# A change to a kernel

A Trainium2 kernel in raw Bass. Each change is traced through the code before it is run; then its result is given, and at the end why.

## The inputs

From the reference program:

~~~python
D_MODEL = 1024
BATCH = 1
SEQ = 512
DEPTH = 2
DEC_BATCH = 1
DEC_SEQ = 32
PAST_LEN = 128
CHUNK = 64
N_MIXERS = 2
N_POOL_LAYERS = (DEPTH + 1) // 2
N_ATTN_LAYERS = DEPTH // 2
POOL_WINDOWS = (2, 4, 8, 16)
N_POOL_GROUPS = 4
POOL_GROUP = D_MODEL // N_POOL_GROUPS
POOL_HIST = max(POOL_WINDOWS) - 1
N_HEADS = 16
HEAD_DIM = D_MODEL // N_HEADS
LEFT_CHUNKS = 8
BAND_CHUNKS = LEFT_CHUNKS + 1
REL_MAX = 256
N_REL = CHUNK + REL_MAX
N_GROUPS = 4
EXPERTS_PER_GROUP = 8
N_EXPERTS = N_GROUPS * EXPERTS_PER_GROUP
TOP_K = 2
D_EXPERT = D_MODEL // 2
MOE_BLOCK = 128
EPS = 1e-6
kernel_name = "streaming_pool_bandattn_hmoe"
f32 = jnp.float32
_drawn_inputs = setup_inputs
def setup_inputs(seed: int = 0) -> dict:
    key = jax.random.key(seed)
    ks = jax.random.split(key, 24)
    def nrm(k, shape, scale):
        return scale * jax.random.normal(k, shape, f32)
    kv_keep = min(LEFT_CHUNKS * CHUNK, PAST_LEN)
    return {
        "x_prompt": nrm(ks[0], (BATCH, SEQ, D_MODEL), 1.0),
        "x_sample": nrm(ks[1], (DEC_BATCH, DEC_SEQ, D_MODEL), 1.0),
        "cache_pool": nrm(ks[2], (N_POOL_LAYERS, DEC_BATCH, POOL_HIST, D_MODEL), 1.0),
        "cache_k": nrm(ks[3], (N_ATTN_LAYERS, DEC_BATCH, kv_keep, N_HEADS, HEAD_DIM), 1.0),
        "cache_v": nrm(ks[4], (N_ATTN_LAYERS, DEC_BATCH, kv_keep, N_HEADS, HEAD_DIM), 1.0),
        "norm_mix": 1.0 + nrm(ks[5], (DEPTH, D_MODEL), 0.02),
        "norm_ffn": 1.0 + nrm(ks[6], (DEPTH, D_MODEL), 0.02),
        "pool_w": nrm(ks[7], (N_POOL_LAYERS, N_POOL_GROUPS, POOL_GROUP, POOL_GROUP), POOL_GROUP ** -0.5),
        "pool_scale": 0.3 + nrm(ks[8], (N_POOL_LAYERS, D_MODEL), 0.05),
        "attn_w_qkv": nrm(ks[9], (N_ATTN_LAYERS, D_MODEL, 3 * D_MODEL), D_MODEL ** -0.5),
        "attn_w_o": nrm(ks[10], (N_ATTN_LAYERS, D_MODEL, D_MODEL), D_MODEL ** -0.5),
        "attn_q_gain": 1.0 + nrm(ks[11], (N_ATTN_LAYERS, HEAD_DIM), 0.02),
        "attn_k_gain": 1.0 + nrm(ks[12], (N_ATTN_LAYERS, HEAD_DIM), 0.02),
        "attn_rel_bias": nrm(ks[13], (N_ATTN_LAYERS, N_HEADS, N_REL), 0.1),
        "moe_w_r1": nrm(ks[14], (DEPTH, D_MODEL, N_GROUPS), D_MODEL ** -0.5),
        "moe_b_r1": nrm(ks[15], (DEPTH, N_GROUPS), 0.01),
        "moe_w_r2": nrm(ks[16], (DEPTH, N_GROUPS, D_MODEL, EXPERTS_PER_GROUP), D_MODEL ** -0.5),
        "moe_b_r2": nrm(ks[17], (DEPTH, N_GROUPS, EXPERTS_PER_GROUP), 0.01),
        "moe_w_gate": nrm(ks[18], (DEPTH, N_EXPERTS, D_MODEL, D_EXPERT), D_MODEL ** -0.5),
        "moe_w_up": nrm(ks[19], (DEPTH, N_EXPERTS, D_MODEL, D_EXPERT), D_MODEL ** -0.5),
        "moe_w_down": nrm(ks[20], (DEPTH, N_EXPERTS, D_EXPERT, D_MODEL), D_EXPERT ** -0.5),
    }
def setup_inputs(seed=0):
    import zlib
    import numpy as np
    out = dict(_drawn_inputs(seed))
    spreads = {}
    factors = {'attn_q_gain': 6.623, 'attn_k_gain': 3.13, 'moe_b_r1': 3.589, 'attn_rel_bias': 2.718}
    for name, (base, spread) in spreads.items():
        noise = np.random.default_rng([zlib.crc32(name.encode()), seed]).standard_normal(out[name].shape)
        drawn = base * np.exp(spread * noise) if base else spread * noise
        out[name] = __import__('jax').numpy.asarray(drawn.astype(out[name].dtype))
    for name, factor in factors.items():
        out[name] = (out[name] * factor).astype(out[name].dtype)
    return out
~~~

## The kernel

This version passes the check below. Parts that the changes do not touch are left out, as marked.

~~~python
from contextlib import ExitStack
import numpy as np
import concourse.bass as bass
from concourse import mybir
P = 128
F32 = mybir.dt.float32
F32R = mybir.dt.float32r
I32 = mybir.dt.int32
ALU = mybir.AluOpType
ACT = mybir.ActivationFunctionType
AX = mybir.AxisListType
EPS = 1e-6
POOL_WINDOWS = (2, 4, 8, 16)
HIST = max(POOL_WINDOWS) - 1
HALO = 16
BLK = 64
NEG = -1e30
PAD = 4096.0
CHUNK = 64
REL_MAX = 256
def shape_constants(T, NT, NB, NEXP, EPG, NG):
    cols, parts = {}, []
    SS = T - (NT - 1) * P
    def put(name, a):
        a = np.asarray(a, np.float32)
        if a.ndim == 1:
            a = np.broadcast_to(a, (P, a.size))
        a = a.reshape(P, -1)
        at = sum(x.shape[1] for x in parts)
# ... lines 30 to 39 stand in the diff
    for g, w in enumerate(POOL_WINDOWS):
        inside = (d >= 0) & (d < w)
        bands += [inside / np.float32(w) - np.eye(P),
# ... lines 43 to 55 left out
    slot = np.arange(BLK)
# ... lines 57 to 64 left out
def encoder(nc, A, O, cols):
    S, D = A["x_prompt"].shape[1:]
    SS = A["x_sample"].shape[1]
    T = S + SS
    NT = -(-T // P)
    ROWS = [P] * (NT - 1) + [SS]
    assert S == (NT - 1) * P and SS == 32 and T == S + SS
    KT = D // P
    NH, HD = A["cache_k"].shape[3:]
    PAIRS = NH // 2
    KEEP = A["cache_k"].shape[2]
    L, NEXP, _, FE = A["moe_w_gate"].shape
    FT = FE // P
    NG = A["moe_w_r1"].shape[2]
    EPG = A["moe_w_r2"].shape[3]
    NR = NG + NEXP
    OVF = (2 * T - 1) // BLK
    NB = NEXP + OVF
# ... lines 83 to 85 left out
    SLOTS = 3
    QUARTERS = 4
    SLOT = KT * 512
# ... lines 89 to 94 left out
    with ctx:
        def sb(name, shape, dt=F32):
            return ctx.enter_context(nc.sbuf_tensor(name, shape, dt))
        def sem(name):
            return ctx.enter_context(nc.semaphore(name))
        def per_layer(name):
            return [sem(f"{name}_{l}") for l in range(L)]
        ring = sb("ring", [P, SLOTS, SLOT])
        pair_at = -(-nc.sbuf_base // 32) * 32
        pair = sb("pair", [P, 2, SLOT])
# ... lines 105 to 110 stand in the diff
        hT_hi = nc.alloc_sbuf_tensor_at("hT_hi", [P, KT, S], F32R, offset=third_at)
        hT_lo = nc.alloc_sbuf_tensor_at("hT_lo", [P, KT, S], F32R, offset=third_at + 4 * KT * S)
# ... lines 113 to 121 stand in the diff
        rstd = sb("rstd", [P, 4, NT])
        spare = sb("spare", [P, 2])
        idx_gather = sb("idx_gather", [BLK, NB], I32)
        idx_scatter = sb("idx_scatter", [BLK, NB], I32)
        slot_gate = sb("slot_gate", [BLK, NB])
        ovf_expert = sb("ovf_expert", [1, OVF], I32)
        ovf_count = sb("ovf_count", [1, 1], I32)
        gcol = [sb(f"gcol{u}", [BLK, 1], I32) for u in range(2)]
        scol = [sb(f"scol{u}", [BLK, 1], I32) for u in range(2)]
        ps = ctx.enter_context(nc.psum_tensor("ps", [P, 8, 512], F32))
        def const(name, rows=P):
            at, n = cols[name]
            return cst[0:rows, at:at + n]
        ident = const("ident")
# ... lines 136 to 144 left out
        at = NT * D
        BUFFERS = 3
        gate_slots = [ring[:, 0, :], pair[:, 0, :], third_pair[:, 0, 0:SLOT]]
        up_slots = [ring[:, 1, :], pair[:, 1, :], third_pair[:, 1, 0:SLOT]]
# ... lines 149 to 159 left out
            "p (c n) -> p c n", c=2 * len(POOL_WINDOWS))
        y_tmp = qk_flat[:, 3 * D + 2 * PW * len(POOL_WINDOWS):4 * D + 2 * PW * len(POOL_WINDOWS)]
# ... lines 162 to 167 stand in the diff
            flat = nat[:, :] if where == "nat" else qk_flat
            a = flat[:, taken[where]:taken[where] + n]
            taken[where] += n
            assert taken[where] <= (NT * D if where == "nat" else 2 * KT * T), where
            names = "abcd"[:len(shape)]
# ... lines 173 to 178 stand in the diff
            r[name] = scratch("nat", NT)
        for name in ("gate", "exp", "step", "slot", "blk", "away"):
# ... lines 181 to 197 stand in the diff
        LOGIT_COLS = 104
        rw_all = sb("rw", [P, KT * NR + LOGIT_COLS - NR])
# ... lines 200 to 222 left out
        HEADS_A_GROUP = P // SS
# ... lines 224 to 235 left out
        consts_in = sem("consts_in")
# ... lines 237 to 243 left out
        gate_in = [sem(f"gate_in{s}") for s in range(BUFFERS)]
        up_in = [sem(f"up_in{s}") for s in range(BUFFERS)]
# ... lines 246 to 257 left out
        rows_out = sem("rows_out")
# ... lines 259 to 265 left out
        route_exp_in = sem("route_exp_in")
        route_exp = sem("route_exp")
# ... lines 268 to 274 stand in the diff
        scol_set = per_layer("scol_set")
        gathered = [[sem(f"gathered{l}_{u}") for u in range(2)] for l in range(L)]
# ... lines 277 to 282 left out
        gu_ps = sem("gu_ps")
# ... lines 284 to 311 left out
        k_out = [sem(f"k_out{i}") for i in range(NT)]
        v_out = sem("v_out")
# ... lines 314 to 321 left out
        s_ps = sem("s_ps")
# ... lines 323 to 334 left out
        wg = A["moe_w_gate"].rearrange("l e (p k) f -> (l e) p (k f)", k=KT)
        wu = A["moe_w_up"].rearrange("l e (p k) f -> (l e) p (k f)", k=KT)
# ... lines 337 to 349 left out
        def f32(a):
            return a.bitcast(F32)
# ... lines 352 to 359 left out
        XT_BANK, GU_BANK, HT_BANK, Y_BANK = 0, 1, 2, 3
        S_BANK, PT_BANK, OT_BANK, WO_BANK = 0, 4, 6, 7
# ... lines 362 to 368 stand in the diff
        OT_GROUP = 4
# ... lines 370 to 382 left out
        LAG = 3
        def products_at(t):
            slot = t - PAIRS - LAG
# ... lines 386 to 394 left out
        def stat(t, k, n=1):
            at = 8 * (t % 4) + k
# ... lines 397 to 408 left out
        def _(sp):
# ... lines 410 to 416 left out
            sp.dma_start(band_w, A["pool_w"][0].rearrange("g (k p) n -> p (g k) n", p=P)).then_inc(pool_maps_in, 16)
            load_x(2)
            sp.dma_start(pool_scale, A["pool_scale"][0:1, :].broadcast_to((P, D))).then_inc(pool_scale_in, 16)
            load_x(3)
            load_x(4)
            sp.dma_start(pool_h[SS:SS + HIST, NT - 1, :], A["cache_pool"][0, 0]).then_inc(hist_in, 16)
            def weights(w, e):
                return w[bass.ds(e, 1)].rearrange("e p n -> (e p) n")
            def load_gate(l, b, s):
                sp.dma_start(gate_slots[s], weights(wg, b + l * NEXP)).then_inc(gate_in[s], 16)
            def load_up(l, b, s):
                sp.dma_start(up_slots[s], weights(wu, b + l * NEXP)).then_inc(up_in[s], 16)
            def load_down(l, b, s):
                sp.dma_start(down_slots[s], weights(wd, b + l * NEXP)).then_inc(down_in[s], 16)
            def load_rows(l):
                sp.wait_ge(rows_scattered, l + 1)
                for i in range(NT):
# ... lines 434 to 436 left out
                    sp.dma_start(yc[i % len(yc)][0:n, :], yb_dram[l][2 * i * P:2 * (i * P + n), :].rearrange(
# ... lines 438 to 443 stand in the diff
                load_down(l, 0, 0)
                if l == 0:
                    load_gate(l, 1, 1)
                    load_up(l, 1, 1)
                    sp.wait_ge(hT_ps, NT)
# ... lines 449 to 455 stand in the diff
                    sp.wait_ge(xn_stored[l], 16 * NT)
# ... lines 457 to 468 stand in the diff
                    load_up(l, b, s % BUFFERS)
                    sp.wait_ge(y_ps, turn * BUFFERS + (l * NEXP + s - 3))
                    load_down(l, b - 1, (s - 1) % BUFFERS)
# ... lines 472 to 478 left out
                with sp.If(n_ovf > 0):
                    sp.wait_ge(y_ps, l * NEXP + NEXP)
                    with sp.Fori(0, n_ovf) as j:
                        e = sp.value_load(ovf_expert[0:1, bass.ds(j, 1)], min_val=0, max_val=NEXP - 1)
                        sp.dma_start(gate_slots[0], weights(wg, e + l * NEXP)).then_inc(o_piece_in[l], 16)
                        sp.dma_start(up_slots[0], weights(wu, e + l * NEXP)).then_inc(o_piece_in[l], 16)
                        sp.dma_start(down_slots[0], weights(wd, e + l * NEXP)).then_inc(o_piece_in[l], 16)
                        sp.wait_ge(o_pe[l], j * 4 + 4)
                        sp.sem_inc(wait_carrier, 1)
                if l == 0:
                    for j in range(QKV_PIECES):
                        if j < 2:
                            sp.wait_ge(gu_ps, NEXP - 1)
# ... lines 492 to 497 left out
                        to = ring[:, j % SLOTS, :].rearrange("p (k e) -> p k e", k=KT)
                        sp.dma_start(to, wqkv[:, :, j * 512:(j + 1) * 512]).then_inc(piece_in[j % SLOTS], 16)
                    sp.wait_ge(quarters_used, QUARTERS * QKV_PIECES)
                    for k in range(KT):
                        sp.wait_ge(s_ps, k + 2)
# ... lines 503 to 508 stand in the diff
                pool.dma_start(rw_groups, A["moe_w_r1"][l].rearrange("(p k) g -> p (k g)", k=KT)).then_inc(router_in[l], 16)
                for g in range(NG):
                    pool.dma_start(rw_experts[:, g, :],
                                   A["moe_w_r2"][l, g].rearrange("(p k) e -> p (k e)", k=KT)).then_inc(router_in[l], 16)
                pool.dma_start(r["bias"][:, 0:NG], A["moe_b_r1"][l:l + 1, :].broadcast_to((P, NG))).then_inc(router_in[l], 16)
                pool.dma_start(r["bias"][:, NG:NR], A["moe_b_r2"][l:l + 1].rearrange("o g e -> o (g e)").broadcast_to((P, NEXP))).then_inc(router_in[l], 16)
            def gather(l, j, v, half, stage):
                if stage >= 2:
                    pool.wait_ge(gathered[l][v], half * 16)
                if stage == 2:
                    pool.wait_ge(table_sb, l + 1)
                if stage >= 2:
                    pool.tensor_copy(gcol[v][:, :], idx_gather[:, bass.ds(j, 1)]).then_inc(gcol_set[l], 1)
                    pool.wait_ge(xT_ps[l], j - 1)
                pool.wait_ge(gcol_set[l], j + 1)
                pool.sem_inc(wait_carrier, 1)
                pool.indirect_dma_start(
                    out=xg[v], out_offset=None, in_=xn_dram[l],
                    in_offset=bass.IndirectOffsetOnAxis(ap=gcol[v][:, :], axis=0),
                    bounds_check=XROWS - 1, oob_is_err=False).then_inc(gathered[l][v], 16)
# ... lines 529 to 540 left out
            def experts(l):
# ... lines 542 to 559 left out
                with pool.If(n_ovf > 0):
# ... lines 561 to 564 left out
                    with pool.Fori(0, n_ovf) as j:
                        pool.tensor_copy(gcol[0][:, :], idx_gather[:, bass.ds(j + NEXP, 1)]).then_inc(o_col[l], 1)
                        pool.tensor_copy(scol[0][:, :], idx_scatter[:, bass.ds(j + NEXP, 1)]).then_inc(o_col[l], 1)
# ... lines 568 to 584 left out
            def pack_router(l):
                pool.wait_ge(router_in[l], 16 * (NG + 3))
                pool.tensor_copy(rw[:, :, 0:NG], rw_groups.rearrange("p (k g) -> p k g", k=KT))
# ... lines 588 to 593 stand in the diff
            pack_router(0)
            experts(0)
# ... lines 596 to 598 left out
            for m in range(units):
                j, i = divmod(m, NT)
                n = ROWS[i]
                if m == 0:
                    pool.wait_ge(qk_gain_in, 32)
                    pool.tensor_scalar(qk_gain[:, 0, :], qk_gain[:, 0, :], float(HD) ** -0.5, None,
                                       ALU.mult).then_inc(gain_scaled, 1)
# ... lines 606 to 609 left out
                pool.tensor_tensor(v, v, g, ALU.mult).then_inc(q_gained, 1)
# ... lines 611 to 640 left out
            pool.dma_start(v_cache, A["cache_v"][0, 0].rearrange("t h d -> t (h d)")).then_inc(v_cache_in, 16)
# ... lines 642 to 646 left out
            for u in range(BIASES, PAIRS * TILES):
                load_bias(u)
# ... lines 649 to 658 stand in the diff
            def link(ins):
                own[0] += 1
                ins.then_inc(act_own, 1)
                act.wait_ge(act_own, own[0])
            def root_mean_square(ph, i, out):
                n = ROWS[i]
                link(act.activation(out, x[0:n, i, :], ACT.Square, accum_out=ssq[0:n, ph, i:i + 1]))
                act.activation(std[0:n, ph, i:i + 1], ssq[0:n, ph, i:i + 1], ACT.Sqrt,
                               bias=const("eps", n), scale=1.0 / D).then_inc(std_ready, 1)
            def split_att(j, quarters=range(QUARTERS)):
                for q in quarters:
                    act.wait_ge(piece_in[j % SLOTS], 16 * (j // SLOTS + 1))
                    if j == 0:
                        act.wait_ge(gu_ps, NEXP)
# ... lines 673 to 749 left out
            def hidT_out(l, b):
                act.wait_ge(hidT_ps[l], b + 1)
                act.activation(hidT[:, :], ps[:, HT_BANK, 0:FT * BLK], ACT.Copy).then_inc(hidT_sb[l], 1)
# ... lines 753 to 757 left out
            def experts(l):
                xT_out(l, 0, 0)
                def body(b, par, half, stage):
# ... lines 761 to 764 left out
                    act.wait_ge(gu_ps, b + (l * NEXP + 1))
# ... lines 766 to 768 left out
                    if stage < NEXP - 1:
                        xT_out(l, b + 1, 1 - par)
                blocks(act, body)
# ... lines 772 to 777 stand in the diff
                        act.wait_ge(o_pe[l], j * 4 + 1)
                        act.activation(xT[:, 0, :], ps[:, XT_BANK, :], ACT.Copy).then_inc(o_act[l], 1)
# ... lines 780 to 782 left out
                        act.activation(hidT[:, :], ps[:, HT_BANK, 0:FT * BLK], ACT.Copy).then_inc(o_act[l], 1)
# ... lines 784 to 788 left out
            for k in range(2):
                src = A["attn_q_gain" if k == 0 else "attn_k_gain"]
                act.dma_start(qk_gain[:, k, :], src[0:1, :].broadcast_to((P, HD))).then_inc(qk_gain_in, 16)
# ... lines 792 to 864 left out
            def weights(t):
                n = unit_keys(t)
                for hd in range(unit_heads(t)):
                    act.wait_ge(s_biased, heads_through(t - 1) + hd + 1)
                    p = p_sb[t % 4][hd][:, 0:n]
                    act.activation(p, p, ACT.Exp, scale=-1.0, bias=stat(t, hd),
                                   accum_out=stat(t, 2 + hd)).then_inc(p_ready, 1)
            def pT_out(t):
# ... lines 873 to 875 left out
                to = pT_sb[t % 2][0]
# ... lines 877 to 934 left out
        def _(dve):
            own = [0]
            def link(ins):
                own[0] += 1
                ins.then_inc(dve_own, 1)
                dve.wait_ge(dve_own, own[0])
# ... lines 941 to 996 left out
            def bc(a, shape, axis):
                return a.unsqueeze(axis).broadcast_to(shape)
            def route(l):
# ... lines 1000 to 1047 left out
                for k in range(2):
                    a4 = r[f"a{k}"].unsqueeze(2).broadcast_to((P, NT, NG, EPG))
# ... lines 1050 to 1083 stand in the diff
                link(V.reduce_sum(r["step"], ts, AX.X))
                link(V.scalar_tensor_tensor(out=r["blk"], in0=off, scalar=float(NEXP - 1), in1=r["step"],
                                            op0=ALU.add, op1=ALU.add))
                V.scalar_tensor_tensor(out=r["slot"], in0=r["step"], scalar=-float(BLK), in1=pos,
                                       op0=ALU.mult, op1=ALU.add)
                link(V.tensor_tensor(r["away"], r["exp"], r["blk"], ALU.subtract))
# ... lines 1090 to 1126 stand in the diff
                    dve.wait_ge(scattered[l][v], half * 16)
                V.tensor_copy(yb[v][:, 0:512], ps[0:BLK, Y_BANK, :]).then_inc(y_lo[l], 1)
            def gated(j):
                return V.scalar_tensor_tensor(out=hidden, in0=silu, scalar=slot_gate[:, bass.ds(j, 1)],
                                              in1=ps[0:BLK, GU_BANK, :], op0=ALU.mult, op1=ALU.mult)
            def experts(l):
                def body(b, par, half, stage):
# ... lines 1134 to 1140 stand in the diff
                y_out(l, NEXP - 2, 0, NEXP // 2 - 1, NEXP - 2)
                y_out(l, NEXP - 1, 1, NEXP // 2 - 1, NEXP - 1)
                n_ovf = dve.value_load(ovf_count[0:1, 0:1], min_val=0, max_val=OVF)
# ... lines 1144 to 1149 left out
            def combine(l, i):
                n = ROWS[i]
                rows = yc[i % len(yc)]
                dve.wait_ge(yc_in[i], 16 * (l + 1))
                link(V.tensor_tensor(rows[0:n, 0:D], rows[0:n, 0:D], rows[0:n, D:2 * D], ALU.add))
                V.tensor_tensor(x[0:n, i, :], x[0:n, i, :], rows[0:n, 0:D], ALU.add).then_inc(x_done[l], 1)
# ... lines 1156 to 1266 left out
        def _(pe):
            mm = nc.tensor.matmul
            def keep_busy(n, bank, rows, cols):
                for _ in range(n):
                    mm(ps[:, bank, :], rows, cols, start=True, stop=True, skip_group_check=True)
# ... lines 1272 to 1275 left out
            def transposes(ph, i):
                n = ROWS[i]
                at = turn(ph, i)
                pe.wait_ge(h_ready, ph * NT + at + 1)
                behind = 1 if ph == 2 else 2
                if at >= behind:
                    pe.wait_ge(hT_hi_sb, (ph - 1) * NT + at - behind + 1)
                    pe.wait_ge(hT_sb, (ph - 1) * NT + at - behind + 1)
                b = transposed_bank(ph, i)
                row = rows_h[0:n, i, :] if ph == 2 else route_row(i)
                src = row.rearrange("p (c k) -> p k c", k=KT)
                for k in range(KT):
                    last = nc.tensor.transpose(ps[:, b + k // 4, 128 * (k % 4):128 * (k % 4) + n],
                                               src[:, k, :], ident[0:n, 0:n])
                last.then_inc(hT_ps, 1)
# ... lines 1291 to 1297 stand in the diff
                pe.wait_ge(h_ready, i + 1)
                if i >= 2:
# ... lines 1300 to 1305 left out
                for c in range(KT):
                    g = c * P // PW
                    at = slice(c * P, (c + 1) * P)
                    out = ps[:, 2 * (i % 2) + c // 4, 128 * (c % 4):128 * (c % 4) + n]
                    if i == NT - 1:
                        rows = SS + HIST
# ... lines 1312 to 1338 left out
            def route(l):
                ph = 1 + 2 * l
                def logits(i):
# ... lines 1342 to 1344 left out
                    bank, at = LOGIT_BANKS[l] + (i == NT - 1), i % (NT - 1) * LOGIT_COLS
# ... lines 1346 to 1368 left out
                    logits(NT - 1)
# ... lines 1370 to 1399 stand in the diff
                    last = mm(ps[0:BLK, GU_BANK, :], rows, up[:, at], start=(k == 0), stop=(k == KT - 1))
                return last
            def down(slot):
                for k in range(FT):
                    rows = hidT[:, k * BLK:(k + 1) * BLK]
                    at = k * D
# ... lines 1406 to 1413 left out
            def experts(l):
# ... lines 1415 to 1428 left out
                def body(b, par, half, s, turn, stage):
                    if stage:
                        transpose_hidden(b - 1, stage - 1)
# ... lines 1432 to 1450 stand in the diff
                with pe.Fori(0, turns) as it:
                    for b in range(BLOCKS_PEELED, BLOCKS_PEELED + SIX):
                        body(it * SIX + b, b % 2, it * BUFFERS + b // 2, b % BUFFERS, it * 2 + b // BUFFERS, BLOCKS_PEELED)
# ... lines 1454 to 1458 left out
                with pe.If(n_ovf > 0):
                    pe.wait_ge(y_lo[l], NEXP)
                    pe.wait_ge(y_hi[l], NEXP)
                    with pe.Fori(0, n_ovf) as j:
# ... lines 1463 to 1468 left out
                        gate_up(0, gate_slots[0], up_slots[0]).then_inc(o_pe[l], 1)
# ... lines 1470 to 1492 left out
            def token_quarter(m, i, q):
                n = ROWS[i]
                for kk in range(KT // QUARTERS):
                    k = q * KT // QUARTERS + kk
                    at = slice(kk * 512, (kk + 1) * 512)
# ... lines 1498 to 1500 left out
            def sample_quarter(m, q):
                for kk in range(KT // QUARTERS):
                    k = q * KT // QUARTERS + kk
                    at = slice(kk * 512, (kk + 1) * 512)
                    rows = hT_sample[:, k, :]
# ... lines 1506 to 1578 left out
            def scores(t):
# ... lines 1580 to 1584 left out
                if t < PROMPT_UNITS:
                    i, pr = unit(t)
                    n = unit_keys(t)
                    for first in range(0, n, 256):
                        at = slice(first, min(n, first + 256))
                        for hd in range(2):
                            rows = slice(HD * hd, HD * (hd + 1))
                            last = mm(ps[:, bank + hd, at], qT[rows, pr, tok(i)], kT[rows, pr, at], start=True, stop=True)
                else:
                    for a in range(HEADS_A_GROUP):
                        h = (t - PROMPT_UNITS) * HEADS_A_GROUP + a
                        rows = slice(HD * (h % 2), HD * (h % 2 + 1))
# ... lines 1597 to 1615 left out
            def values(t):
                pe.wait_ge(pT_first, t + 1)
                if t < PROMPT_UNITS:
# ... lines 1619 to 1622 left out
                    at = pr % OT_GROUP * P
# ... lines 1624 to 1645 left out
            def sample_product(hf):
# ... lines 1647 to 1650 left out
                for k in range(KT):
                    at = k % HEADS_A_GROUP * SS
# ... lines 1653 to 1693 left out
def kernel(**inputs):
# ... lines 1695 to 1706 left out
    B, S, D = inputs["x_prompt"].shape
    SS = inputs["x_sample"].shape[1]
    T = S + SS
    NEXP = inputs["moe_w_gate"].shape[1]
    NG, _, EPG = inputs["moe_w_r2"].shape[1:]
# ... lines 1712 to 1714 left out
    consts, bands, cols = shape_constants(T, -(-T // P), NEXP + (2 * T - 1) // BLK, NEXP, EPG, NG)
    give("consts", consts)
    give("bands", bands)
    NH, HD = inputs["cache_k"].shape[3:]
# ... lines 1719 to 1725 left out
~~~

## The check

Each version is built for the chip and then run in the instruction-level simulator with its race detector on. The run must end, and the outputs must be finite and agree with the reference within bounds. A version can fail by a data race, a semaphore race, a deadlock, NaN or inf, wrong values, a read of memory that it has not written, or a refusal by the build. The simulator fills memory that was never written with NaN and refuses most reads of bytes that still belong to an earlier tile.

## Change 1, to the kernel above

~~~diff
--- before.py
+++ after.py
@@ -30,10 +30,10 @@
         cols[name] = (at, a.shape[1])
         parts.append(a)
     p = np.arange(P)
+    put("before", p[:, None] < p[None, :])
+    put("ones", np.ones((P, P)))
     put("ident", np.eye(P))
     put("flip", np.eye(P)[::-1])
-    put("before", p[:, None] < p[None, :])
-    put("ones", np.ones((P, P)))
     put("fold", p[:, None] % SS == np.arange(SS)[None, :])
     d = p[None, :] - p[:, None]
     bands = []
@@ -105,6 +105,7 @@
         w_hi = nc.alloc_sbuf_tensor_at("w_hi", [P, QUARTERS, QUART], F32R, offset=pair_at)
         w_lo = nc.alloc_sbuf_tensor_at("w_lo", [P, QUARTERS, QUART], F32R, offset=pair_at + 4 * SLOT)
         x = sb("x", [P, NT, D])
+        nat_at = -(-nc.sbuf_base // 32) * 32
         nat = sb("nat", [P, NT * D])
         third_at = -(-nc.sbuf_base // 32) * 32
         third_pair = sb("third_pair", [P, 2, KT * T])
@@ -113,9 +114,12 @@
         hT_sample = nc.alloc_sbuf_tensor_at("hT_sample", [P, KT, 2 * SS], F32R, offset=third_at + 8 * KT * S)
         xT = sb("xT", [P, 2, KT * BLK])
         hidT = sb("hidT", [P, FT * BLK])
+        qk_at = -(-nc.sbuf_base // 32) * 32
         qk = sb("qk", [P, 2, KT * T])
         gain = sb("gain", [P, D])
+        cst_at = -(-nc.sbuf_base // 32) * 32
         cst = sb("cst", [P, A["consts"].shape[1]])
+        counting = nc.alloc_sbuf_tensor_at("counting", [P, 2, P], F32R, offset=cst_at + 4 * cols["before"][0])
         qk_gain = sb("qk_gain", [P, 2, HD])
         ssq = sb("ssq", [P, 4, NT])
         std = sb("std", [P, 4, NT])
@@ -162,6 +166,7 @@
         dT_at = 4 * D + 2 * PW * len(POOL_WINDOWS)
         dT = [qk_flat[:, dT_at + u * D:dT_at + (u + 1) * D].rearrange("p (c t) -> p c t", c=KT) for u in range(2)]
         assert dT_at + 2 * D <= 2 * KT * T
+        FIRST = 2
         taken = {"nat": 2 * D, "qk": route_at}
         def scratch(where, *shape):
             n = int(np.prod(shape))
@@ -173,6 +178,12 @@
             if len(shape) > 1:
                 a = a.rearrange(f"p ({' '.join(names)}) -> p {' '.join(names)}", **dict(zip(names, shape)))
             return a
+        def rounded(name, where, *shape):
+            at = taken[where] = -(-taken[where] // 8) * 8
+            scratch(where, *shape)
+            base = nat_at if where == "nat" else qk_at
+            t = nc.alloc_sbuf_tensor_at(name, [P, *shape], F32R, offset=base + 4 * at)
+            return t[(slice(None),) * (len(shape) + 1)]
         PT = 2 * NT
         r = {}
         for name in ("m1", "s1", "pg", "kk", "ma", "mb", "dg", "eg", "den", "rden"):
@@ -181,17 +192,18 @@
             r[name] = scratch("nat", PT)
         r["pos_off"] = scratch("nat", 2, PT)
         r["A"] = scratch("nat", 2, NT, NEXP)
-        r["Vt"] = scratch("nat", 2, NT, NB)
-        r["Vr"] = scratch("nat", 2, NT, 2, NB)
+        r["first"] = rounded("first_rows", "nat", 2 * NT, FIRST)
+        r["Vg"] = scratch("nat", 2, NT, NB)
         r["logit"] = scratch("nat", NT, NR)
         for name in ("d1", "e1", "eq1", "oh1"):
             r[name] = scratch("nat", NT, NG)
         for name in ("l2", "l2b", "eq2", "a0", "a1"):
             r[name] = scratch("nat", NT, EPG)
-        r["M"] = scratch("nat", NT, NEXP)
+        r["M"] = rounded("chosen_rows", "nat", NT, NEXP)
         for name in ("extra", "incl", "offs"):
             r[name] = scratch("nat", NEXP)
-        r["S"] = scratch("qk", PT, BLK)
+        r["S"] = rounded("slot_rows", "qk", PT, BLK)
+        r["Vi"] = rounded("index_rows", "qk", 2, NT, 2, NB)
         r["tmp"] = scratch("qk", max(2 * PT * NEXP, NEXP * STEPS, OVF * NEXP))
         r["tmp2"] = scratch("qk", max(PT * NB, OVF * NEXP))
         r["bias"] = sb("router_bias", [P, NR])[:, :]
@@ -268,7 +280,10 @@
         chosen = sem("chosen")
         ranks_ps = sem("ranks_ps")
         slots_ready = sem("slots_ready")
-        tokens_ps = sem("tokens_ps")
+        index_ps = sem("index_ps")
+        first_ps = sem("first_ps")
+        half_gu_ps = sem("half_gu_ps")
+        halves_in = sem("halves_in")
         table_ps = sem("table_ps")
         table_sb = sem("table_sb")
         gcol_set = per_layer("gcol_set")
@@ -362,7 +377,8 @@
         WO_SAMPLE_BANKS = (7, 5)
         RAW_BANKS, QKT_BANK = 6, 6
         QK_TILES = [(0, 1), (2, 3), (4,)]
-        LOGIT_BANKS, TOKENS_BANK, TABLE_BANK = (6, 4), 1, 3
+        LOGIT_BANKS, INDEX_BANK, TABLE_BANK = (6, 4), 2, 3
+        FIRST_BANK, SPARE_BANK = 5, 4
         TILES = NT - 1
         PROMPT_UNITS = PAIRS * TILES
         UNITS = PROMPT_UNITS + GROUPS
@@ -438,6 +454,8 @@
                         "(t k) d -> t (k d)", k=2)).then_inc(yc_in[i], 16)
             for l in range(L):
                 if l == 1:
+                    sp.wait_ge(s_ps, UNITS)
+                    load_down(1, 1, 1)
                     sp.wait_ge(oT_sb, OT_ALL)
                 load_gate(l, 0, 0)
                 load_up(l, 0, 0)
@@ -449,7 +467,6 @@
                     sp.wait_ge(xn_stored[l], 16 * NT)
                     load_down(l, 1, 1)
                 else:
-                    load_down(l, 1, 1)
                     sp.wait_ge(att_y, 2 * NT)
                     load_gate(l, 1, 1)
                     load_up(l, 1, 1)
@@ -457,12 +474,16 @@
                 sp.wait_ge(logit_ps, 2 * (l + 1))
                 load_gate(l, 2, 2)
                 load_up(l, 2, 2)
+                sp.wait_ge(half_gu_ps, l + 1)
+                for to, w in ((gate_slots[0], wg), (up_slots[0], wu)):
+                    sp.dma_start(to[:, 0:SLOT // 2], weights(w, 3 + l * NEXP)[:, 0:SLOT // 2]).then_inc(halves_in, 16)
+                sp.wait_ge(gu_ps, l * NEXP + 1)
+                sp.dma_start(gate_slots[0][:, SLOT // 2:SLOT],
+                             weights(wg, 3 + l * NEXP)[:, SLOT // 2:SLOT]).then_inc(gate_in[0], 16)
+                sp.dma_start(up_slots[0][:, SLOT // 2:SLOT],
+                             weights(wu, 3 + l * NEXP)[:, SLOT // 2:SLOT]).then_inc(up_in[0], 16)
                 sp.wait_ge(table_sb, l + 1)
-                sp.wait_ge(gathered[l][0], 16)
                 load_down(l, 2, 2)
-                sp.wait_ge(gu_ps, l * NEXP + 1)
-                load_gate(l, 3, 0)
-                load_up(l, 3, 0)
                 def body(b, turn, s):
                     sp.wait_ge(gu_ps, turn * BUFFERS + (l * NEXP + s - 2))
                     load_gate(l, b, s % BUFFERS)
@@ -503,6 +524,10 @@
                         sp.dma_start(wo_all[:, k, :], wo[:, k, :]).then_inc(wo_in, 16)
                 else:
                     load_rows(1)
+            sp.wait_ge(v_out, 16 * 2 * NT)
+            for i in range(NT):
+                sp.wait_ge(k_out[i], 32)
+            sp.wait_ge(rows_out, 32 + 16 * NT)
         @block.gpsimd
         def _(pool):
             def load_router(l):
@@ -588,6 +613,9 @@
                 pool.tensor_copy(rw[:, :, NG:NR].rearrange("p k (g e) -> p g k e", g=NG),
                                  rw_experts.rearrange("p g (k e) -> p g k e", k=KT)).then_inc(rw_set, 1)
             pool.memset(rw_all[:, KT * NR:], 0.0)
+            pool.wait_ge(consts_in, 16)
+            pool.tensor_copy(counting[:, 0, :], const("before"))
+            pool.tensor_copy(counting[:, 1, :], const("ones"))
             pool.wait_ge(x_in[NT - 1], 16)
             pool.wait_ge(delta_ps, 1)
             load_router(0)
@@ -649,10 +677,6 @@
                 hide_later_chunk(u - 1)
             hide_later_chunk(PAIRS * TILES - 1)
             experts(1)
-            pool.wait_ge(rows_out, 32 + 16 * NT)
-            pool.wait_ge(v_out, 16 * 2 * NT)
-            for i in range(NT):
-                pool.wait_ge(k_out[i], 32)
         @block.scalar
         def _(act):
             own = [0]
@@ -772,6 +796,7 @@
                 y_out(l, NEXP - 2, 0, NEXP // 2 - 1, NEXP - 2)
                 hidT_out(l, NEXP - 1)
                 y_out(l, NEXP - 1, 1, NEXP // 2 - 1, NEXP - 1)
+                act.wait_ge(table_sb, l + 1)
                 n_ovf = act.value_load(ovf_count[0:1, 0:1], min_val=0, max_val=OVF)
                 with act.If(n_ovf > 0):
                     with act.Fori(0, n_ovf) as j:
@@ -1050,34 +1075,37 @@
                     ins = V.tensor_tensor(r["A"][:, k, :, :].rearrange("p i (g e) -> p i g e", g=NG), a4, oh4, ALU.mult)
                 link(ins)
                 V.tensor_tensor(r["M"], r["A"][:, 0, :, :], r["A"][:, 1, :, :], ALU.add).then_inc(chosen, 1)
+                token = const("token").unsqueeze(1).broadcast_to((P, 2, NT))
+                V.tensor_tensor(r["first"].rearrange("p (k i) b -> p k i b", k=2), r["A"][:, :, :, 0:FIRST],
+                                bc(token, (P, 2, NT, FIRST), 3), ALU.mult)
                 chosen_rows = r["A"].rearrange("p k i e -> p (k i) e")
                 sp = (P, PT, NEXP)
                 tmp = r["tmp"][:, 0:2 * PT * NEXP].rearrange("p (v m e) -> p v m e", v=2, e=NEXP)
                 link(V.tensor_tensor(tmp[:, 0, :, :], chosen_rows, bc(const("iota_expert"), sp, 1), ALU.mult))
                 link(V.reduce_sum(r["exp"], tmp[:, 0, :, :], AX.X))
-                dve.wait_ge(route_exp, l * 2 + 2)
-                link(V.reduce_sum(r["s1"], r["e1"], AX.X))
-                V.tensor_scalar(r["den"], r["eg"], 1.0, None, ALU.add)
-                link(V.reciprocal(r["pg"], r["s1"]))
-                V.reciprocal(r["rden"], r["den"])
-                link(V.tensor_tensor(r["pg"], r["pg"], const("valid"), ALU.mult))
-                link(V.tensor_tensor(r["gate"][:, 0:NT], r["pg"], r["rden"], ALU.mult))
-                link(V.tensor_tensor(r["gate"][:, NT:PT], r["gate"][:, 0:NT], r["eg"], ALU.mult))
                 dve.wait_ge(ranks_ps, l + 1)
                 ranks = ps[:, 0, 0:NT * NEXP].rearrange("p (i e) -> p i e", e=NEXP)
                 cnt = ps[:, 0, NT * NEXP:(NT + 1) * NEXP]
+                pos, off = r["pos_off"][:, 0, :], r["pos_off"][:, 1, :]
+                so, sn, s4 = (P, PT, BLK), (P, PT, NB), (P, 2, NT, NB)
+                link(V.tensor_tensor(tmp[:, 0, :, :].rearrange("p (k i) e -> p k i e", k=2), r["A"],
+                                     bc(ranks, (P, 2, NT, NEXP), 1), ALU.mult))
+                link(V.reduce_sum(pos, tmp[:, 0, :, :], AX.X))
+                V.tensor_tensor(r["S"], bc(pos, so, 2), bc(const("iota_slot"), so, 1),
+                                ALU.is_equal).then_inc(slots_ready, 1)
                 sc = (P, NEXP, STEPS)
                 t = r["tmp2"][:, 0:NEXP * STEPS].rearrange("p (e s) -> p e s", e=NEXP)
                 link(V.tensor_tensor(t, bc(cnt, sc, 2), bc(const("steps"), sc, 1), ALU.is_gt))
-                V.tensor_tensor(tmp[:, 0, :, :].rearrange("p (k i) e -> p k i e", k=2), r["A"],
-                                bc(ranks, (P, 2, NT, NEXP), 1), ALU.mult)
+                dve.wait_ge(first_ps, l + 1)
+                for u in range(FIRST):
+                    V.tensor_scalar(gcol[u][:, :], ps[0:BLK, FIRST_BANK, u:u + 1], PAD, None,
+                                    ALU.add).then_inc(gcol_set[l], 1)
                 link(V.reduce_sum(r["extra"], t, AX.X))
-                link(V.tensor_tensor_scan(out=r["incl"], data0=const("ones")[:, 0:NEXP], data1=r["extra"],
+                link(V.tensor_tensor_scan(out=r["incl"], data0=f32(counting[:, 1, 0:NEXP]), data1=r["extra"],
                                           initial=0.0, op0=ALU.mult, op1=ALU.add))
                 link(V.tensor_tensor(r["offs"], r["incl"], r["extra"], ALU.subtract))
                 link(V.tensor_tensor(tmp[:, 1, :, :], chosen_rows, bc(r["offs"], sp, 1), ALU.mult))
-                link(V.reduce_sum(r["pos_off"], tmp, AX.X))
-                pos, off = r["pos_off"][:, 0, :], r["pos_off"][:, 1, :]
+                link(V.reduce_sum(off, tmp[:, 1, :, :], AX.X))
                 ts = r["tmp2"][:, 0:PT * STEPS].rearrange("p (m s) -> p m s", m=PT)
                 ss = (P, PT, STEPS)
                 link(V.tensor_tensor(ts, bc(pos, ss, 2), bc(const("steps"), ss, 1), ALU.is_ge))
@@ -1090,37 +1118,35 @@
                 link(V.scalar_tensor_tensor(out=r["away"], in0=r["step"], scalar=0.0, in1=r["away"],
                                             op0=ALU.is_equal, op1=ALU.mult))
                 link(V.tensor_tensor(r["blk"], r["blk"], r["away"], ALU.add))
-                so, sn, s4 = (P, PT, BLK), (P, PT, NB), (P, 2, NT, NB)
                 tb = r["tmp2"][:, 0:PT * NB].rearrange("p (m b) -> p m b", m=PT)
+                tb4 = tb.rearrange("p (k i) b -> p k i b", k=2)
+                V.tensor_tensor(r["S"], bc(r["slot"], so, 2), bc(const("iota_slot"), so, 1), ALU.is_equal)
                 link(V.tensor_tensor(tb, bc(r["blk"], sn, 2), bc(const("iota_block"), sn, 1), ALU.is_equal))
-                V.tensor_tensor(r["S"], bc(r["slot"], so, 2), bc(const("iota_slot"), so, 1), ALU.is_equal)
-                tb4 = tb.rearrange("p (k i) b -> p k i b", k=2)
-                V.tensor_tensor(r["Vt"], tb4, bc(const("token").unsqueeze(1).broadcast_to((P, 2, NT)), s4, 3),
+                V.tensor_tensor(r["Vi"][:, :, :, 0, :], tb4, bc(token, s4, 3), ALU.mult)
+                V.tensor_tensor(r["Vi"][:, :, :, 1, :], tb4,
+                                bc(const("row").rearrange("p (k i) -> p k i", k=2), s4, 3),
                                 ALU.mult).then_inc(slots_ready, 1)
-                V.tensor_tensor(r["Vr"][:, :, :, 0, :], tb4, bc(const("row").rearrange("p (k i) -> p k i", k=2), s4, 3),
-                                ALU.mult)
-                V.tensor_tensor(r["Vr"][:, :, :, 1, :], tb4, bc(r["gate"].rearrange("p (k i) -> p k i", k=2), s4, 3),
+                dve.wait_ge(route_exp, l * 2 + 2)
+                link(V.reduce_sum(r["s1"], r["e1"], AX.X))
+                V.tensor_scalar(r["den"], r["eg"], 1.0, None, ALU.add)
+                link(V.reciprocal(r["pg"], r["s1"]))
+                V.reciprocal(r["rden"], r["den"])
+                link(V.tensor_tensor(r["pg"], r["pg"], const("valid"), ALU.mult))
+                link(V.tensor_tensor(r["gate"][:, 0:NT], r["pg"], r["rden"], ALU.mult))
+                link(V.tensor_tensor(r["gate"][:, NT:PT], r["gate"][:, 0:NT], r["eg"], ALU.mult))
+                V.tensor_tensor(r["Vg"], tb4, bc(r["gate"].rearrange("p (k i) -> p k i", k=2), s4, 3),
                                 ALU.mult).then_inc(slots_ready, 1)
-                dve.wait_ge(tokens_ps, l + 1)
-                for u in range(2):
-                    V.tensor_scalar(gcol[u][:, :], ps[0:BLK, TOKENS_BANK, u:u + 1], PAD, None,
-                                    ALU.add).then_inc(gcol_set[l], 1)
-                V.tensor_scalar(idx_gather[:, :], ps[0:BLK, TOKENS_BANK, 0:NB], PAD, None, ALU.add)
-                dve.wait_ge(slots_ready, 2 * l + 2)
                 so = (P, OVF, NEXP)
                 ta = r["tmp"][:, 0:OVF * NEXP].rearrange("p (b e) -> p b e", e=NEXP)
-                tb = r["tmp2"][:, 0:OVF * NEXP].rearrange("p (b e) -> p b e", e=NEXP)
-                iota_o = bc(const("iota_block")[:, 0:OVF], so, 2)
-                V.tensor_tensor(ta, iota_o, bc(r["offs"], so, 1), ALU.is_ge)
-                link(V.tensor_tensor(tb, iota_o, bc(r["incl"], so, 1), ALU.is_lt))
-                link(V.tensor_tensor(ta, ta, tb, ALU.mult))
-                link(V.tensor_tensor(ta, ta, bc(const("iota_expert"), so, 1), ALU.mult))
+                link(V.tensor_tensor(ta, bc(const("iota_block")[:, 0:OVF], so, 2), bc(r["incl"], so, 1), ALU.is_ge))
                 link(V.reduce_sum(r["extra"][:, 0:OVF], ta, AX.X))
-                link(V.tensor_copy(ovf_expert[0:1, :], r["extra"][0:1, 0:OVF]))
+                V.tensor_copy(ovf_expert[0:1, :], r["extra"][0:1, 0:OVF])
                 V.tensor_copy(ovf_count[0:1, :], r["incl"][0:1, NEXP - 1:NEXP])
+                dve.wait_ge(index_ps, l + 1)
+                V.tensor_scalar(idx_gather[:, :], ps[0:BLK, INDEX_BANK, 0:NB], PAD, None, ALU.add)
+                V.tensor_scalar(idx_scatter[:, :], ps[0:BLK, INDEX_BANK, NB:2 * NB], PAD, None, ALU.add)
                 dve.wait_ge(table_ps, l + 1)
-                V.tensor_scalar(idx_scatter[:, :], ps[0:BLK, TABLE_BANK, 0:NB], PAD, None, ALU.add)
-                V.tensor_copy(slot_gate[:, :], ps[0:BLK, TABLE_BANK, NB:2 * NB]).then_inc(table_sb, 1)
+                V.tensor_copy(slot_gate[:, :], ps[0:BLK, TABLE_BANK, 0:NB]).then_inc(table_sb, 1)
             def y_out(l, j, v, half, stage):
                 dve.wait_ge(y_ps, j + (l * NEXP + 1))
                 if stage >= 2:
@@ -1134,7 +1160,9 @@
                     if stage >= 2:
                         y_out(l, b - 2, par, half - 1, stage - 2)
                     dve.wait_ge(silu_sb[l], b + 1)
-                    if stage:
+                    if stage == 0:
+                        dve.wait_ge(table_sb, l + 1)
+                    else:
                         dve.wait_ge(hidT_ps[l], b)
                     gated(b).then_inc(hidden_sb[l], 1)
                 blocks(dve, body)
@@ -1291,7 +1319,7 @@
             pe.wait_ge(spare_set, 2)
             keep_busy(6, 0, xT_flat[:, 0:P], xT_flat[:, 0:512])
             pe.wait_ge(consts_in, 16)
-            some = cst[:, 0:512]
+            some = cst[:, 2 * P:2 * P + 512]
             pe.wait_ge(bands_in, 16)
             def deltas(i):
                 n = ROWS[i]
@@ -1370,30 +1398,34 @@
                 keep_busy(6, 0, ident, some)
                 pe.wait_ge(chosen, l + 1)
                 M = r["M"]
-                mm(ps[:, 0, 0:NT * NEXP], const("before"), M.rearrange("p i e -> p (i e)"), start=True, stop=True,
+                mm(ps[:, 0, 0:NT * NEXP], counting[:, 0, :], M.rearrange("p i e -> p (i e)"), start=True, stop=True,
                    skip_group_check=True)
                 for i in range(NT):
                     behind = ps[:, 0, (i + 1) * NEXP:(NT + 1) * NEXP].rearrange("p (k e) -> p k e", e=NEXP)
-                    last = mm(behind, const("ones"), M[:, i, :].unsqueeze(1).broadcast_to((P, NT - i, NEXP)),
+                    last = mm(behind, counting[:, 1, :], M[:, i, :].unsqueeze(1).broadcast_to((P, NT - i, NEXP)),
                               start=False, stop=True, skip_group_check=True)
                 last.then_inc(ranks_ps, 1)
-                def table(out, rows):
-                    for m in range(PT):
-                        last = mm(out, r["S"][:, m, :], rows[:, m, :], start=(m == 0), stop=(m == PT - 1))
-                    return last
-                keep_busy(7, 2, ident, some)
-                pe.wait_ge(slots_ready, 2 * l + 1)
-                table(ps[0:BLK, TOKENS_BANK, 0:NB], r["Vt"].rearrange("p k i b -> p (k i) b")).then_inc(tokens_ps, 1)
-                pe.wait_ge(slots_ready, 2 * l + 2)
-                table(ps[0:BLK, TABLE_BANK, 0:2 * NB],
-                      r["Vr"].rearrange("p k i c b -> p (k i) (c b)")).then_inc(table_ps, 1)
+                keep_busy(3, SPARE_BANK, ident, some)
+                pe.wait_ge(slots_ready, 3 * l + 1)
+                table(ps[0:BLK, FIRST_BANK, 0:FIRST], r["S"], r["first"]).then_inc(first_ps, 1)
+            def table(out, slots, rows):
+                for m in range(PT):
+                    last = mm(out, slots[:, m, :], rows[:, m, :], start=(m == 0), stop=(m == PT - 1))
+                return last
+            def tables(l):
+                pe.wait_ge(slots_ready, 3 * l + 2)
+                table(ps[0:BLK, INDEX_BANK, 0:2 * NB], r["S"],
+                      r["Vi"].rearrange("p k i c b -> p (k i) (c b)")).then_inc(index_ps, 1)
+                pe.wait_ge(slots_ready, 3 * l + 3)
+                table(ps[0:BLK, TABLE_BANK, 0:NB], f32(r["S"]),
+                      r["Vg"].rearrange("p k i b -> p (k i) b")).then_inc(table_ps, 1)
             def block_transposes(u):
                 src = xg[u].rearrange("s (c k) -> s k c", k=KT)
                 for k in range(KT):
                     last = nc.tensor.transpose(ps[:, XT_BANK, k * BLK:(k + 1) * BLK], src[:, k, :], ident[0:BLK, 0:BLK])
                 return last
-            def gate_up(buf, gate, up):
-                for k in range(KT):
+            def gate_up(buf, gate, up, ks=range(KT)):
+                for k in ks:
                     at = slice(k * 512, (k + 1) * 512)
                     rows = xT[:, buf, k * BLK:(k + 1) * BLK]
                     mm(ps[BLK:P, GU_BANK, :], rows, gate[:, at], start=(k == 0), stop=(k == KT - 1))
@@ -1432,19 +1464,27 @@
                     pe.wait_ge(xT_sb[l], b + 1)
                     pe.wait_ge(gate_in[s], landed(l, s, turn))
                     pe.wait_ge(up_in[s], landed(l, s, turn))
+                    if stage == BUFFERS:
+                        pe.wait_ge(halves_in, 32 * (l + 1))
                     pe.sem_inc(wait_carrier, 1)
-                    gate_up(par, gate_slots[s], up_slots[s]).then_inc(gu_ps, 1)
+                    if stage == 0:
+                        gate_up(par, gate_slots[s], up_slots[s], range(KT // 2)).then_inc(half_gu_ps, 1)
+                        gate_up(par, gate_slots[s], up_slots[s], range(KT // 2, KT)).then_inc(gu_ps, 1)
+                        tables(l)
+                    else:
+                        gate_up(par, gate_slots[s], up_slots[s]).then_inc(gu_ps, 1)
                     if stage < NEXP - 1:
                         pe.wait_ge(gathered[l][1 - par], (half + par) * 16 + 16)
                         pe.sem_inc(wait_carrier, 1)
                         block_transposes(1 - par).then_inc(xT_ps[l], 1)
                     if stage:
                         down_block(b - 1, (s - 1) % BUFFERS, turn - (s == 0), stage - 1)
-                keep_busy(3, HT_BANK, ident, some)
+                keep_busy(8, SPARE_BANK, ident, some)
                 pe.wait_ge(gathered[l][0], 16)
                 block_transposes(0).then_inc(xT_ps[l], 1)
-                pe.wait_ge(table_sb, l + 1)
                 for b in range(BLOCKS_PEELED):
+                    if b == 1:
+                        pe.wait_ge(table_sb, l + 1)
                     body(b, b % 2, b // 2, b % BUFFERS, b // BUFFERS, b)
                 SIX = 2 * BUFFERS
                 turns = (NEXP - 1 - BLOCKS_PEELED) // SIX
~~~

### Trace

1. Hunks in order.
- `shape_constants`: "before" and "ones" move to columns 0:128 and 128:256, "ident" to 256:384, "flip" to 384:512.
- Allocation: `nat_at`, `qk_at`, `cst_at`; F32R alias `counting` over the first 256 constant columns.
- Scratch: `rounded`; new `first`, `Vg`, `Vi`; `M` and `S` become F32R; `Vt` and `Vr` go.
- Semaphores: `index_ps`, `first_ps`, `half_gu_ps`, `halves_in`; `tokens_ps` goes.
- Banks: INDEX 2, FIRST 5, SPARE 4, TABLE 3.
- SP: layer 1 `load_down(1, 1, 1)` moves behind `s_ps`; block 3's gate/up load is split; `gathered` wait removed; final output waits arrive from Pool.
- Pool: two in-place copies into `counting`.
- ACT: wait on `table_sb` before `value_load`.
- DVE `route`: reordered; three `slots_ready` increments a layer. DVE `body`: `table_sb` wait at stage 0.
- PE: `some` moves to 256:768; `counting` operands; `tables(l)` inside block 0; `table_sb` wait moves to b == 1.

2. Sizes: T=544, NT=5, PT=10, NEXP=32, OVF=1087//64=16, NB=48, KT=8, SLOT=4096. `nat` has 5120 columns and scratch starts at 2048. It loses 480+960 and gains 480+20 plus padding, so it shrinks. `qk` has 8704 columns. From `route_at` it now needs 640+960+640+512=2752, against 1792 before. `route_at` is left out; `assert taken[where] <= ... 2 * KT * T` guards the end, but neighbours at fixed offsets are not visible. `rounded` aligns `at` to 8 elements (32 bytes) and then calls `scratch`, so the alias and the reserved range agree.

3. Can the in-place `counting` copies race? They follow `pool.wait_ge(consts_in, 16)`. `some` starts at column 256 and `ident` sits there too, so the printed early PE reads miss columns 0:256. PE first reads `counting` after `chosen`, which depends on logits and the packed router weights. Pool issues `pack_router` after the copies, and each core runs its share in order; the last pack's `rw_set` completion therefore covers them. Both F32R halves hold only 0 and 1.

4. Is `cst[:, 256:768]` inside the tensor? Visible puts give 512+32, and `const` calls name iota, token, row, steps, valid and eps columns besides. Those whose sizes show are 64+48+32+5+10+5, roughly 710 to 730 with steps and eps. Further puts may stand in the omitted lines 43 to 64, so the width cannot be formed. This stays an unclosed risk.

5. First table. `first` = A[..., 0:2] × token, and `S` = (pos == slot). Expert e's block 0 is block e and holds pos 0..63, so slot = pos there, and pos ≥ 64 matches nothing. Columns 0 and 1 equal the old Vt columns for blocks 0 and 1. An empty slot gives 0+4096, out of range for the gather as before. With token − PAD, magnitudes are at most 4096 and need 12 bits or fewer, which the F32R path carries if it keeps that many; the Trainium skill does not say how many.

6. Is `S` overwritten while PE reads it? PE reads after `slots_ready` 3l+1 and increments `first_ps`; DVE executes `dve.wait_ge(first_ps, l + 1)` before rewriting `S` with r["slot"]. Closed. `Vi` raises the count to 3l+2 and `Vg` to 3l+3. For l=1 these are 4, 5, 6; the old `2 * l + 2` self-wait is gone. PE's thresholds match.

7. DVE read-after-write. "VectorE: DVE Perf Modes" in the Trainium skill warns that DRAIN does not protect such reads. `pos`, `extra`, `incl`, `offs`, `off`, `blk`, `tb`, `pg` and `gate` all pass through `link`. `slot` is followed by the linked `away`. `den` is followed by the linked reciprocal before `rden` reads it, and `rden` by the linked `pg` product. `tb` in `tmp2` remains unmodified until `Vg`. `ta` uses `tmp`, no longer live.

8. Overflow expert: the sum over e of (b ≥ incl[e]) counts experts ending at or before b, which is exactly the owner for b < n_ovf. Unused entries become 32, but `Fori(0, n_ovf)` never loads them.

9. PSUM. Ranks are in bank 0. DVE reads ranks and counts under `link` before it writes `gcol`; the gather follows `gcol_set`, and `block_transposes(0)` into bank 0 follows `gathered`. Closed. Layer 1 logits use banks 4 and 5, while `keep_busy(3, SPARE_BANK...)` and the first table follow `chosen`, computed from the logits. Index bank 2 and table bank 3 are filled in block 0. The next PE users, `transpose_hidden(0)` and the down product, follow `table_sb` at b == 1, which DVE increments after reading both banks.

10. The split product. At stage 0, k=0..3 reads columns 0:2048 and increments `half_gu_ps`; SP then overwrites only 0:2048. k=4..7 reads 2048:4096, released by `gu_ps` l*32+1. `start=(k == 0)` is in the first half and `stop` in the second, with no other write to bank 1 between. Block 3 waits on gate_in[0] and up_in[0] at turn 1 and on `halves_in` 32 or 64, the full sum of its two DMAs. Is block 3 reached with stage 3? DVE's `y_out(..., stage - 2)` needs its loop stage at least 4 for the scattered wait, which suggests four or more peeled blocks; a peel of 3 also yields stage 3. The PE value is not printed.

11. Deadlock. PE in block 0 waits for `slots_ready` 3l+3. DVE reaches it needing only ranks, `first_ps` and ACT's `route_exp`. It then waits for `index_ps` and `table_ps`, which PE issues without needing `gated(0)`. SP's half wait needs gate 0 and up 0, loaded earlier. No cycle appears.

12. Removed waits. `load_down(l, 2, 2)` lost `gathered[l][0]`, but `gu_ps` for block 0 already implies it, and `table_sb` remains. ACT, PE, SP and DVE each have a `table_sb` wait before `ovf_count` or `slot_gate`; Pool has one at stage 2. SP's final waits keep the output totals.

13. `load_down(1, 1, 1)` now needs only `s_ps` UNITS=36. The location of `down_slots[1]` is left out. It formerly landed before `att_y`, so it cannot hold data needed by the output projection. If it lies in `qk`, q and k end with the last scores. If it held values or probabilities it would race, and no printed line shows that.

14. ACT's silu of block 0 may now be written while routing scratch is live, since PE no longer waits for `table_sb` first. Its buffer is not printed either.

15. Weighing. The riskiest new accesses are the early overwrite of half a slot, closed by `sp.wait_ge(half_gu_ps, l + 1)` with `halves_in`, and the rewrite of `S`, closed by `first_ps`. What remains rests on unprinted placements: constant width, `down_slots[1]`, silu. No fault follows from the printed lines, so a pass is expected.

Verdict before the run: it passes the check (chance of passing: 75 in 100).

### Result

The version passed the check. It also gave the right result on a Trainium2 chip.

## Why change 1 passed

A near version read memory that it had not written, or went out of bounds:

~~~text
RuntimeError: Attempt to read data for sbuf tensor cst (id: 20) accessed memory that's potentially conflicting with
  - counting_54 (line 122, 
~~~

From that version to this one:

~~~diff
--- before.py
+++ after.py
@@ -31,8 +31,8 @@
         parts.append(a)
     p = np.arange(P)
+    put("before", p[:, None] < p[None, :])
+    put("ones", np.ones((P, P)))
     put("ident", np.eye(P))
     put("flip", np.eye(P)[::-1])
-    put("before", p[:, None] < p[None, :])
-    put("ones", np.ones((P, P)))
     put("fold", p[:, None] % SS == np.arange(SS)[None, :])
     d = p[None, :] - p[:, None]
@@ -1102,5 +1102,5 @@
                                     ALU.add).then_inc(gcol_set[l], 1)
                 link(V.reduce_sum(r["extra"], t, AX.X))
-                link(V.tensor_tensor_scan(out=r["incl"], data0=const("ones")[:, 0:NEXP], data1=r["extra"],
+                link(V.tensor_tensor_scan(out=r["incl"], data0=f32(counting[:, 1, 0:NEXP]), data1=r["extra"],
                                           initial=0.0, op0=ALU.mult, op1=ALU.add))
                 link(V.tensor_tensor(r["offs"], r["incl"], r["extra"], ALU.subtract))
@@ -1320,5 +1320,5 @@
             keep_busy(6, 0, xT_flat[:, 0:P], xT_flat[:, 0:512])
             pe.wait_ge(consts_in, 16)
-            some = cst[:, 0:512]
+            some = cst[:, 2 * P:2 * P + 512]
             pe.wait_ge(bands_in, 16)
             def deltas(i):
~~~

The easiest place to break was ownership of the constant bytes. `counting` is a second tensor laid over `cst` from `cols["before"][0]`, and Pool writes its 256 columns. After those writes, the bytes must be read through `counting`, as the message shows: a read of `cst` "potentially conflicting with" `counting_54`.

In the near version, `ident` and `flip` came first, so `counting` lay over columns 256:512. There, `some = cst[:, 0:512]` took in all of it, and the scan read `const("ones")[:, 0:NEXP]`, also under the name `cst`. The message is cut before the reading instruction, but PE reads `some` in `keep_busy(6, 0, ident, some)` before it issues the matmuls whose `ranks_ps` DVE waits for ahead of the scan, so the read of `some` comes first.

Here "before" and "ones" sit at 0:256. `some = cst[:, 2 * P:2 * P + 512]` starts at 256, beside `ident` at 256:384, so it misses the alias. The scan reads `f32(counting[:, 1, 0:NEXP])`, the name that wrote the bytes. Pool's own two `const` reads come before the write of the columns each one reads. The reorder and the shift need each other: with "before" still at 256, the shifted slice would cover the alias again.

The rounding leaves 0 and 1 unchanged, so a read under the wrong name would likely fetch the same numbers on a chip; not run.

The trace in hindsight. Step 3 came nearest: it saw that `some` and `ident` miss columns 0:256, but asked only about a race. No step checked the scan's new operand by name, and step 15 ranked the half-slot overwrite and `S` as riskiest, so the near version's fault was only partly closed.

Step 13 says the load "formerly landed before att_y". The old lines show it issued ahead of `sp.wait_ge(att_y, 2 * NT)`, with no completion wait between, so landing is not shown.

The passing run settles, for the simulator, the doubts of steps 4, 13 and 14, which rested on left-out placements: the constant width, `down_slots[1]` and silu. Step 10 left the PE peel count open and noted that a peel of 3 also yields stage 3. The other counts hold as far as printed.

To carry over. When a change lays a new tensor over part of an existing one and writes through it, list every later read of those bytes up to where the old name writes them again, wide filler slices included, and check that each uses the new name or misses the range.
